# A change to a kernel

A Trainium2 kernel in Tile for eight cores. Each change is traced through the code before it is run; then its result is given, and at the end why.

## The inputs

From the reference program:

~~~python
D_MODEL = 1024
BATCH = 1
SEQ = 512
DEPTH = 2
CHUNK = 64
EPS = 1e-6
D_RNN = 1536
RNN_BLOCKS = 16
BLOCK_W = D_RNN // RNN_BLOCKS
CONV_WIDTH = 4
LRU_C = 8.0
HEAD_DIM = 64
N_Q_HEADS = D_MODEL // HEAD_DIM
N_KV_HEADS = 2
GROUP = N_Q_HEADS // N_KV_HEADS
WINDOW = 128
WINDOW_CHUNKS = WINDOW // CHUNK
KEYS_PER_BLOCK = WINDOW_CHUNKS * CHUNK
NEG_INF = -1e30
D_FF = ((8 * D_MODEL // 3 + 255) // 256) * 256
kernel_name = "yoco_rglru_swa_sink_alibi_sandwich"
_drawn_inputs = setup_float32
def setup_float32(seed: int = 0) -> dict:
    key = jax.random.key(0)
    ks = jax.random.split(key, 24)
    n_a = DEPTH // 2
    n_b = DEPTH - n_a
    f32 = jnp.float32
    nrm = lambda k, shape, fan: jax.random.normal(k, shape, f32) * fan ** -0.5
    gain = lambda k, shape: 1.0 + 0.05 * jax.random.normal(k, shape, f32)
    a0 = jax.random.uniform(ks[9], (n_a, D_RNN), f32, 0.9, 0.999)
    sig = a0 ** (1.0 / LRU_C)
    return {
        "x": jax.random.normal(ks[0], (BATCH, SEQ, D_MODEL), f32),
        "a_w_in": nrm(ks[1], (n_a, D_MODEL, 2 * D_RNN), D_MODEL),
        "a_conv_w": nrm(ks[2], (n_a, CONV_WIDTH, D_RNN), CONV_WIDTH),
        "a_conv_b": 0.01 * jax.random.normal(ks[3], (n_a, D_RNN), f32),
        "a_w_rg": nrm(ks[4], (n_a, RNN_BLOCKS, BLOCK_W, BLOCK_W), BLOCK_W),
        "a_b_rg": 0.01 * jax.random.normal(ks[5], (n_a, RNN_BLOCKS, BLOCK_W), f32),
        "a_w_ig": nrm(ks[6], (n_a, RNN_BLOCKS, BLOCK_W, BLOCK_W), BLOCK_W),
        "a_b_ig": 0.01 * jax.random.normal(ks[7], (n_a, RNN_BLOCKS, BLOCK_W), f32),
        "a_lam": jnp.log(sig / (1.0 - sig)),
        "a_w_out": nrm(ks[8], (n_a, D_RNN, D_MODEL), D_RNN),
        "kv_norm": gain(ks[10], (D_MODEL,)),
        "w_kv": nrm(ks[11], (D_MODEL, 2 * N_KV_HEADS * HEAD_DIM), D_MODEL),
        "b_w_q": nrm(ks[12], (n_b, D_MODEL, N_Q_HEADS * HEAD_DIM), D_MODEL),
        "b_sinks": jax.random.normal(ks[13], (n_b, N_Q_HEADS), f32),
        "b_w_o": nrm(ks[14], (n_b, N_Q_HEADS * HEAD_DIM, D_MODEL), N_Q_HEADS * HEAD_DIM),
        "ffn_w_gu": nrm(ks[15], (DEPTH, D_MODEL, 2 * D_FF), D_MODEL),
        "ffn_w_down": nrm(ks[16], (DEPTH, D_FF, D_MODEL), D_FF),
        "mix_pre": gain(ks[17], (DEPTH, D_MODEL)),
        "mix_post": gain(ks[18], (DEPTH, D_MODEL)),
        "ffn_pre": gain(ks[19], (DEPTH, D_MODEL)),
        "ffn_post": gain(ks[20], (DEPTH, D_MODEL)),
    }
def setup_float32(seed=0):
    import zlib
    import numpy as np
    out = dict(_drawn_inputs(seed))
    spreads = {}
    factors = {'a_b_rg': 23.658, 'a_b_ig': 8.0}
    for name, (base, spread) in spreads.items():
        noise = np.random.default_rng([zlib.crc32(name.encode()), seed]).standard_normal(out[name].shape)
        drawn = base * np.exp(spread * noise) if base else spread * noise
        out[name] = __import__('jax').numpy.asarray(drawn.astype(out[name].dtype))
    for name, factor in factors.items():
        out[name] = (out[name] * factor).astype(out[name].dtype)
    return out
def setup_inputs():
    return {k: jnp.asarray(v).astype(jnp.bfloat16) for k, v in setup_float32(0).items()}
~~~

## The kernel

This version passes the check below. Parts that the changes do not touch are left out, as marked.

~~~python
import math
import concourse.bass as bass
from concourse import mybir
from concourse.masks import make_identity
BF = mybir.dt.bfloat16
F32 = mybir.dt.float32
I32 = mybir.dt.int32
AF = mybir.ActivationFunctionType
OP = mybir.AluOpType
AX = mybir.AxisListType
GROUPS = [list(range(8))]
C3 = ("core_a", "core_b", "hbm")
D = 1024
S = 512
DT = 8
FF = 352
FW = [128, 128, 96]
# ... lines 18 to 29 stand in the diff
    return {
        "a_conv_w": (None, None, C3),
        "a_conv_b": (None, C3),
        "a_w_rg": (None, C3, None, None),
        "a_b_rg": (None, C3, None),
        "a_w_ig": (None, C3, None, None),
        "a_b_ig": (None, C3, None),
        "a_lam": (None, C3),
        "a_w_out": (None, C3, None),
        "b_w_q": (None, None, C3),
        "b_sinks": (None, C3),
# ... lines 41 to 49 left out
class Task:
    __slots__ = ("eng", "cost", "lat", "fn", "deps", "bufs", "aset", "succ", "prio", "left", "ready", "seq", "dma", "bonus", "start", "dur", "tag", "pick", "hook")
class Schedule:
    LAT = {"PE": 0.26, "ACT": 0.18, "DVE": 0.16, "POOL": 0.15, "SP": 0.0, "NIL": 0.0}
    def __init__(self):
        self.tasks, self.bonus, self.tag = [], 0.0, None
    def op(self, eng, cost, fn, deps=(), bufs=(), lat=None, aset=None, dma=0.0):
        k = Task()
        k.pick = k.hook = None
        cost = dict.fromkeys(eng, cost) if not isinstance(cost, dict) else cost
        eng = list(cost)
        k.dma, k.bonus, k.tag = dma, self.bonus, self.tag
        k.eng, k.cost, k.fn, k.bufs, k.aset = eng, cost, fn, list(bufs), aset
        k.lat = lat
        k.deps = [d for d in deps if d is not None]
        k.succ, k.seq = [], len(self.tasks)
        for d in k.deps:
            d.succ.append(k)
        for b in k.bufs:
            b.users.append(k)
        self.tasks.append(k)
        return k
    def after(self, k, deps):
        for d in deps:
            if d not in k.deps:
                k.deps.append(d)
                d.succ.append(k)
    def run(self, issue):
        order, left = [], {k: len(k.succ) for k in self.tasks}
        stack = [k for k in self.tasks if not left[k]]
        while stack:
            k = stack.pop()
            order.append(k)
            for d in k.deps:
                left[d] -= 1
                if not left[d]:
                    stack.append(d)
        for k in order:
            k.prio = min(c + (self.LAT[g] if k.lat is None else k.lat) for g, c in k.cost.items()) + k.dma + max((s.prio for s in k.succ), default=0.0)
        for k in self.tasks:
            k.left, k.ready = len(k.deps), 0.0
# ... lines 91 to 97 stand in the diff
        while todo:
            for item in [e for e in ends if e[0] <= now + 1e-9]:
                ends.remove(item)
                for b in item[1].bufs:
                    b.left -= 1
                    if not b.left and b.tag:
                        taken[b.tag] -= 1
            started = True
            while started:
                started = False
                best = None
                at = {g: max(v, now) for g, v in free.items()}
                order = [(k.prio + k.bonus - (SWITCH if len(k.cost) == 1 and k.aset and aset and k.aset != aset else 0.0), -k.seq, k)
                         for k in avail if k.ready <= now + 1e-9]
                for _, _, k in sorted(order, reverse=True):
                    need = {}
                    for b in k.bufs:
# ... lines 115 to 120 stand in the diff
                        best = (0.0, k, e)
                        break
                    at[e] += k.cost[e]
                if best:
                    started = True
                    _, k, e = best
                    avail.remove(k)
                    for b in k.bufs:
                        if b.tile is None:
                            if b.tag:
                                taken[b.tag] = taken.get(b.tag, 0) + 1
                            b.tile = b.pool.tile(b.shape, b.dtype, name=b.tag, tag=b.tag)
                    dur = k.cost[e]
                    lat = self.LAT[e] if k.lat is None else k.lat
                    if e == "ACT" and k.aset and k.aset != aset:
                        issue_set(k.aset)
                        aset = k.aset
                        dur += 1.3
                    k.start, k.dur = now, dur
                    if k.hook:
                        k.hook(e)
                    issue(k, e)
                    free[e] = now + dur
                    end = now + dur + lat
# ... lines 145 to 150 stand in the diff
                        s.left -= 1
                        s.ready = max(s.ready, end)
                        if not s.left:
                            avail.append(s)
            if free["ACT"] <= now + 1e-9:
                soon = [k for k in avail if k.ready > now + 1e-9 and k.aset and len(k.cost) == 1 and k.cost.get("ACT")]
                soon = min(soon, key=lambda k: k.ready, default=None)
                if soon is not None and soon.aset != aset:
                    issue_set(soon.aset)
                    aset = soon.aset
                    free["ACT"] = now + 1.3
            times = [v for v in free.values() if v > now + 1e-9] + [e[0] for e in ends if e[0] > now + 1e-9]
            times += [k.ready for k in avail if k.ready > now + 1e-9]
# ... lines 164 to 166 left out
            now = min(times)
        self.end = now
SLOTS = {}
issue_set = None
def kernel(tc, ins, outs):
    global issue_set
    nc = tc.nc
    out = outs[0]
    V, A, P, TE, SP = nc.vector, nc.scalar, nc.gpsimd, nc.tensor, nc.sync
    SC = Schedule()
    SLOTS.clear()
    issue_set = A.preload_act_table_set
    cpool = tc.sbuf_pool(name="const", bufs=1)
    wpool = tc.sbuf_pool(name="work", bufs=1)
    ps = tc.psum_pool(name="ps", bufs=1)
    with cpool as cp, wpool as wp, ps as pp:
        def buf(tag, shape, dtype, slots=2, pool=None):
            SLOTS[tag] = slots
            return Buf(_Slots(pool or wp, slots), tag, slots, shape, dtype)
        class _Slots:
            def __init__(self, pool, n):
                self.pool, self.n = pool, n
            def tile(self, shape, dtype, name, tag):
                return self.pool.tile(shape, dtype, name=name, tag=tag, bufs=self.n)
        def pmm(shape):
            return buf("mm", shape, F32, 4, pp)
        def pst():
            return buf("st", [128, TMAX // 2], F32, 2, pp)
        def ptr(shape, dtype=BF):
            return buf("tr", shape, dtype, 2, pp)
        def pe(n, cols):
            return n * max(0.054, cols / 1950.0 + 0.003)
        def act(n, psum=True):
            return (n + (61 if psum else 112)) / 1200.0
        def dve(n, fast=1):
            return (n / fast + 66) / 960.0
        def ew(n, pool=True):
            c = {"DVE": dve(n)}
            if pool:
                c["POOL"] = (2.37 * n + 40) / 960.0
            return c
        def eng_of(e):
            return P if e == "POOL" else V
# ... lines 210 to 218 stand in the diff
        def load(q, o, i, us, gate=None, after=()):
# ... lines 220 to 256 stand in the diff
        w_dn = [cp.tile([128, 3, D], BF, name=f"w_dn{l}") for l in range(2)]
        wqr = cp.tile([128, DT, 128], BF, name="wqr")
        wkvr = cp.tile([128, DT, 2, 64], BF, name="wkvr")
        wkv = cp.tile([128, DT, 128], BF, name="wkv")
        wq = cp.tile([128, DT, 128], BF, name="wq")
        wo = cp.tile([128, D], BF, name="wo")
        l_gu, l_dn, l_q, l_kv, l_o, l_out = [[], []], [[], []], [], [], [], []
        def load_out(after):
            l_out.append(load("SP", w_out[:], ins["a_w_out"][0].rearrange("(n c) d -> c n d", c=96), 1.2, lambda: w_out[0:1, 0, 0:1], after))
        def load_ffn(l, *after):
            after = list(after) + [[]] * 6
            for o, base in ((0, 0), (FF, 2816)):
                for k in (0, 4) if l else (0,):
                    kk = 4 if l else 8
                    l_gu[l].append(load("SP", w_gu[l][:, k:k + kk, o:o + FF],
                                        ins["ffn_w_gu"][l, 128 * k:128 * (k + kk), bass.ds(pid * FF + base, FF)].rearrange("(k p) c -> p k c", p=128), 0.275 * kk,
                                        lambda o=o, k=k: w_gu[l][0:1, k, o:o + 1], after.pop(0)))
            l_dn[l].append(load("SP", w_dn[l][:, 0:2, :], ins["ffn_w_down"][l, 0:256, :].rearrange("(k p) d -> p k d", p=128), 1.6,
                                lambda: w_dn[l][0:1, 0, 0:1], after.pop(0)))
            l_dn[l].append(load("SP", w_dn[l][0:96, 2, :], ins["ffn_w_down"][l, 256:352, :], 0.6, lambda: w_dn[l][0:1, 2, 0:1], after.pop(0)))
        def load_att(after):
            kvh = pid // 4
            for i, base in ((0, 0), (1, 128)):
                l_kv.append(load("SP", wkvr[:, :, i, :],
                                 ins["w_kv"][:, bass.ds(kvh * 64 + base, 64)].rearrange("(k p) c -> p k c", p=128), 0.73,
                                 lambda i=i: wkvr[0:1, 0, i, 0:1], after))
            l_q.append(load("SP", wqr[:], ins["b_w_q"][0].rearrange("(k p) c -> p k c", p=128), 1.46, lambda: wqr[0:1, 0, 0:1], after))
            l_o.append(load("SP", wo[:], ins["b_w_o"][0], 0.76, lambda: wo[0:1, 0:1], after))
        ident = cp.tile([128, 128], BF, name="ident")
        make_identity(nc, ident[:])
        ones = cp.tile([128, 128], BF, name="ones")
        V.memset(ones[:], 1.0 / D)
        tiny = cp.tile([128, 1], F32, name="tiny")
# ... lines 290 to 295 stand in the diff
        slp = cp.tile([128, 16], F32, name="slp")
        P.iota(slp[:], pattern=[[1, 16]], base=1, channel_multiplier=0, allow_small_or_imprecise_dtypes=True)
        kvT = cp.tile([128, 64 + S], BF, name="kvT")
        P.memset(kvT[:, 0:64], 0.0)
# ... lines 300 to 308 stand in the diff
        res = cp.tile([64, 8, D], BF, name="res")
        eps = cp.tile([128, TMAX // 8], BF, name="eps")
        epsf = cp.tile([128, TMAX // 8], F32, name="epsf")
        V.memset(epsf[:], 1e-6 * D / 64)
        V.tensor_copy(eps[:], epsf[:])
        V.tensor_tensor(out=epsf[64:128], in0=epsf[64:128], in1=eps[64:128], op=OP.subtract)
        V.tensor_copy(eps[64:128], epsf[64:128])
        hn_a = cp.tile([128, DT, S], BF, name="hn_a")
        gT = cp.tile([128, 72], F32, name="gT")
        h = cp.tile([128, DT, 64], F32, name="h")
        parT = cp.tile([96, 2, 5], F32, name="parT")
# ... lines 320 to 324 left out
        sl2 = cp.tile([128, 2], F32, name="sl2")
        sink = cp.tile([128, 1], F32, name="sink")
        nsink = cp.tile([128, 1], F32, name="nsink")
        bias = cp.tile([128, 2, 128], F32, name="bias")
        identf = cp.tile([128, 128], F32, name="identf")
        MIX_PRE, MIX_POST, FFN_PRE, FFN_POST, KVN = 0, 2, 4, 6, 8
        def gain(v, n):
            return gT[:, v * 8:(v + 1) * 8].unsqueeze(2).to_broadcast([128, DT, n])
        xp = ptr([128, DT, 64])
        def f():
            for k in range(DT):
# ... lines 336 to 344 stand in the diff
                TE.transpose(pt[:, b, 0:5], par[:, b * 96:(b + 1) * 96], ident[0:5, 0:5])
        tk = SC.op(["PE"], 0.1, lambda e: f2(), l_par, bufs=[pt])
        t_par = SC.op(["DVE"], dve(16), lambda e: V.tensor_copy(parT[:], pt[:, :, 0:5]), [tk], [pt])
        def f3(e, b, k):
            if e == "ACT":
# ... lines 350 to 356 stand in the diff
            V.tensor_tensor(out=e2[:], in0=lam, in1=e1[:], op=OP.min)
        tk = SC.op(["DVE"], 0.3, lambda e: f4(), [t_par])
        tk = SC.op(["ACT"], 0.12, lambda e: A.activation(e2[:], e2[:], AF.Exp), [tk], aset=SET_LNEXP)
        tk = SC.op(["ACT"], 0.12, lambda e: A.activation(e2[:], e2[:], AF.Ln, bias=one1[0:96, :]), [tk], aset=SET_LNEXP)
        t_slp = SC.op(["ACT"], 0.12, lambda e: A.activation(slp[:], slp[:], AF.Exp, scale=-0.5 * math.log(2.0)), aset=SET_LNEXP)
        def f5():
            V.tensor_scalar_max(e1[:], e1[:], 0.0)
            V.tensor_add(e2[:], e2[:], e1[:])
            V.tensor_scalar_mul(sp4[:], e2[:], 4.0)
        t_sp = SC.op(["DVE"], 0.7, lambda e: f5(), [tk])
        sp_ = ptr([128, 2], F32)
        tk = SC.op(["PE"], 0.1, lambda e: TE.matmul(sp_[:], ones[0:1, :], snk[:], start=True, stop=True), [l_snk], [sp_])
        t_snb = SC.op(["DVE"], 0.1, lambda e: V.tensor_scalar_mul(snb[:], sp_[:], float(D)), [tk], [sp_])
        def f7():
            for i in range(2):
                hh = slice(64 * i, 64 * i + 64)
                P.tensor_copy(sink[hh, :], snb[hh, i:i + 1])
                P.tensor_scalar(out=bias[hh, 1, :], in0=nd[hh, :], scalar1=sl2[hh, i:i + 1], scalar2=-1.0, op0=OP.mult, op1=OP.mult)
            P.tensor_scalar(out=nsink[:], in0=sink[:], scalar1=-1.0, scalar2=None, op0=OP.mult)
            P.memset(bias[:, 0, 0:64], -1e30)
            P.tensor_copy(bias[:, 0, 64:128], bias[:, 1, 64:128])
            P.tensor_copy(identf[:], ident[:])
        t_nd = SC.op(["ACT"], 0.2, lambda e: A.activation(nd[:], dist[:], AF.Abs))
        t_sl = SC.op(["DVE"], 0.08, lambda e: V.tensor_copy(sl2[:], slp[:, bass.ds(vpid * 2, 2)]), [t_slp])
        t_bias = SC.op(["POOL"], 1.5, lambda e: f7(), [t_sl, t_snb, t_nd])
# ... lines 382 to 391 left out
        def rstd(j, src, deps, bufs, psum=False):
            t = PIECES[j] // 8
            sq = buf("sq", [128, DT, TMAX // 8], BF, 3)
            def square(e):
                if e == "ACT":
                    A.activation(sq[:, :, 0:t], src(), AF.Square)
                else:
                    V.tensor_tensor(out=sq[:, :, 0:t], in0=src(), in1=src(), op=OP.mult)
            tk = SC.op(None, {"ACT": act(8 * t, False)} if psum else {"ACT": act(8 * t, False), "DVE": dve(8 * t)}, square, deps, [sq] + bufs)
# ... lines 401 to 410 left out
            tk = SC.op(["DVE"], dve(4 * t), lambda e: V.tensor_reduce(out=X(), in_=st[:, 0:4 * t].rearrange("p (k i) -> p i k", k=4), axis=AX.X, op=OP.add), [tk], [st, xv])
            steps = []
            def first(e):
                if e == "DVE":
                    V.tensor_scalar(out=Y().bitcast(I32), in0=X().bitcast(I32), scalar1=-0.5, scalar2=float(0x5f3759df), op0=OP.mult, op1=OP.add)
                    return
                A.activation(U(), X(), AF.Ln)
            def chosen(e):
                if e == "DVE":
                    return
                steps[0].cost, steps[0].aset = {"ACT": act(t, False)}, SET_LNEXP
                for q in steps[1:]:
                    q.cost = {"NIL": 0.0}
            def exp_or_square(e):
                if e == "ACT":
                    A.activation(Y(), U(), AF.Exp, scale=-0.5)
                else:
                    V.tensor_tensor(out=U(), in0=Y(), in1=Y(), op=OP.mult)
            def on_dve(fn):
                return lambda e: fn() if e == "DVE" else None
            tk = SC.op(None, {"DVE": dve(t), "ACT": act(t, False)}, first, [tk], [xv, y, u], aset=SET_LNEXP)
            tk.hook = chosen
            tk.pick = lambda g, aset: 1.75 if g == "DVE" else ACT_RSTD + (0.0 if aset == SET_LNEXP else 1e3)
            for i in range(2):
                tk = SC.op(["DVE"], dve(t), exp_or_square if i == 0 else on_dve(lambda: V.tensor_tensor(out=U(), in0=Y(), in1=Y(), op=OP.mult)), [tk], [y, u])
                steps.append(tk)
                tk = SC.op(["DVE"], dve(t), on_dve(lambda: V.scalar_tensor_tensor(out=U(), in0=U(), scalar=-0.5, in1=X(), op0=OP.mult, op1=OP.mult)), [tk], [xv, u])
                steps.append(tk)
                tk = SC.op(["DVE"], dve(t), on_dve(lambda: V.scalar_tensor_tensor(out=Y(), in0=U(), scalar=1.5, in1=Y(), op0=OP.add, op1=OP.mult)), [tk], [y, u])
                steps.append(tk)
            return y, tk
        def bc(r, t):
            return r[:, 0:t].unsqueeze(1).to_broadcast([128, DT, t])
        def hview(j):
            return h[:, :, OFF[j] // 8:(OFF[j] + PIECES[j]) // 8]
        def pre_norm(j, gv, deps):
            t = PIECES[j] // 8
            snd = buf("snd", [128, DT * TMAX // 8], BF, 3)
            sv = lambda: snd[:, 0:DT * t].rearrange("p (k i) -> p k i", k=DT)
            r, tk = rstd(j, lambda: hview(j), deps, [])
            if gv is None:
                tk = SC.op(None, ew(8 * t), lambda e: eng_of(e).tensor_tensor(out=sv(), in0=hview(j), in1=bc(r, t), op=OP.mult), [tk], [snd, r])
            else:
                hg = buf("hg", [128, DT, TMAX // 8], F32, 3)
                t2 = SC.op(None, ew(8 * t), lambda e: eng_of(e).tensor_tensor(out=hg[:, :, 0:t], in0=hview(j), in1=gain(gv, t), op=OP.mult), list(deps) + [t_g], [hg])
                tk = SC.op(None, ew(8 * t), lambda e: eng_of(e).tensor_tensor(out=sv(), in0=hg[:, :, 0:t], in1=bc(r, t), op=OP.mult), [tk, t2], [snd, r, hg])
            tk = SC.op(["POOL"], 0.3, lambda e: all_gather(ex_hn[j][:], snd[:, 0:DT * t]), [tk], [snd], lat=0.3, dma=1.46 * t / 32)
            return ex_hn[j], [tk]
# ... lines 459 to 479 stand in the diff
                        TE.transpose(xp[:, k, :], xs[:, k * 128:(k + 1) * 128], ident[:])
                tk = SC.op(["PE"], pe(8, 128), ftx, [tk], [xs, xp])
                done.append([copy_op(lambda i=i, k0=k0: hn_a[:, k0:k0 + 4, 128 * i:128 * i + 128], lambda k0=k0, xp=xp: xp[:, k0:k0 + 4, :],
                                     512, [tk], [xp]) for k0 in (0, 4)])
            return done
        def post_norm(j, gv, tk, on_pe):
            t = PIECES[j] // 8
            mix = pmm([128, DT * TMAX // 8]) if on_pe else buf("mx", [128, DT * TMAX // 8], F32, 3)
            def mm():
                for r in range(8):
                    TE.matmul(mix[:, 0:DT * t], ident[:], ex_rs[j][:, r, :], start=(r == 0), stop=(r == 7))
            if on_pe:
                tk = SC.op(["PE"], pe(8, 8 * t), lambda e: mm(), [tk], [mix])
            else:
                s4 = buf("s4", [128, 4, DT * TMAX // 8], BF, 2)
                s2 = buf("s2", [128, 2, DT * TMAX // 8], F32, 2)
                n = DT * t
                tk = SC.op(["DVE"], dve(4 * n, 2), lambda e: V.tensor_tensor(out=s4[:, :, 0:n], in0=ex_rs[j][:, 0:4, :], in1=ex_rs[j][:, 4:8, :], op=OP.add), [tk], [s4])
                tk = SC.op(["DVE"], dve(2 * n), lambda e: V.tensor_tensor(out=s2[:, :, 0:n], in0=s4[:, 0:2, 0:n], in1=s4[:, 2:4, 0:n], op=OP.add), [tk], [s4, s2])
                tk = SC.op(["DVE"], dve(n), lambda e: V.tensor_tensor(out=mix[:, 0:n], in0=s2[:, 0, 0:n], in1=s2[:, 1, 0:n], op=OP.add), [tk], [s2, mix])
            m3 = lambda: mix[:, 0:DT * t].rearrange("p (k i) -> p k i", k=DT)
            mg = buf("mg", [128, DT, TMAX // 8], F32, 3)
            t2 = SC.op(["DVE"], dve(8 * t), lambda e: V.tensor_tensor(out=mg[:, :, 0:t], in0=m3(), in1=gain(gv, t), op=OP.mult), [tk, t_g], [mix, mg])
            r, tk = rstd(j, m3, [tk], [mix], on_pe)
            tk = SC.op(None, ew(8 * t), lambda e: eng_of(e).tensor_tensor(out=mg[:, :, 0:t], in0=mg[:, :, 0:t], in1=bc(r, t), op=OP.mult), [tk, t2], [mg, r])
            return SC.op(None, ew(8 * t), lambda e: eng_of(e).tensor_add(hview(j), hview(j), mg[:, :, 0:t]), [tk, t_h], [mg])
        def copy_op(o, i, n, deps, bufs, engs=("DVE", "ACT")):
            return SC.op(None, {g: act(n) if g == "ACT" else (n + 130) / 960.0 for g in engs},
                         lambda e: A.copy(o(), i()) if e == "ACT" else V.tensor_copy(o(), i()), deps, bufs, lat=0.2)
        def out_proj(j, parts, deps, bufs):
            T = PIECES[j]
            t = T // 8
            snd = buf("part", [128, 8, DT * TMAX // 8], BF, 3)
            sv = lambda: snd[:, :, 0:DT * t].rearrange("p s (k i) -> p k s i", k=DT)
            cps = []
            for d0 in range(0, DT, 2):
                acc = pmm([128, 2, 256])
                def mm(e, d0=d0, acc=acc):
                    for i in range(2):
                        for n, (lhs, rhs) in enumerate(parts):
                            TE.matmul(acc[:, i, 0:T], lhs(d0 + i), rhs(), start=(n == 0), stop=(n == len(parts) - 1))
                tk = SC.op(["PE"], pe(2 * len(parts), T), mm, deps, [acc] + bufs)
                cps.append(copy_op(lambda d0=d0: sv()[:, d0:d0 + 2], lambda acc=acc: acc[:, :, 0:T].rearrange("p k (s i) -> p k s i", s=8),
                                   2 * T, [tk], [acc, snd]))
            return SC.op(["POOL"], 0.3, lambda e: all_to_all(ex_rs[j][:], snd[:, :, 0:DT * t]), cps, [snd], lat=0.3, dma=1.46 * t / 32)
        def rhs_of(hn, j, k):
            if hn is hn_a:
                return hn_a[:, k, OFF[j]:OFF[j] + PIECES[j]]
            return hn[:].rearrange("p r (k i) -> p r k i", k=DT)[:, :, k, :]
        def mm8(o, lhs, hn, j):
            for k in range(DT):
                TE.matmul(o, lhs(k), rhs_of(hn, j, k), start=(k == 0), stop=(k == DT - 1))
        prev = {"scan": None, "xbr": None, "k": None}
        in_set, lns = {}, []
        def rglru(j, hn, t_hn):
            T, c0 = PIECES[j], OFF[j]
            group = SETS[j]
            ended = [n for n in (group - 1,) if n >= 0]
            mine = [in_set.setdefault((group, q), []) for q in range(2)]
            px, pg, pc = (pmm([96, 2, 256]) for _ in range(3))
            xc = xca[:, :, c0:c0 + T]
            th = buf("th", [96, 2, 2, TMAX], F32, 3)
# ... lines 542 to 548 stand in the diff
                    for k in range(4):
                        q = 97 if k == 3 else 96
                        TE.matmul(pc[:, b, 0:T], diag[0:q, b, k, :], xbr[0:q, b, c0 + k:c0 + k + T], start=(k == 0), stop=(k == 3))
# ... lines 552 to 558 stand in the diff
                pr = pmm([96, 2, 256])
                def mg(e, w=w, pr=pr):
                    for b in range(2):
                        TE.matmul(pr[:, b, 0:T], w_g[:, w, b, :], xc[:, b, :], start=True, stop=True)
                tk = SC.op(["PE"], pe(2, T), mg, [t_xc] + l_g + l_b, [pr])
                t_th.append(SC.op(["ACT"], act(2 * T), lambda e, w=w, pr=pr: A.activation(th[:, w, :, 0:T], pr[:, :, 0:T], AF.Tanh, scale=0.5), [tk] + [q for n in ended for q in in_set[n, 1]], [pr, th], aset=SET_GELU))
            t_z = SC.op(["DVE"], dve(2 * T), lambda e: V.scalar_tensor_tensor(
                out=tz[:, :, 0:T], in0=th[:, 0, :, 0:T], scalar=1.0, in1=sp4[:].unsqueeze(2).to_broadcast([96, 2, T]), op0=OP.add, op1=OP.mult), [t_th[0], t_sp], [th, tz])
            tk = SC.op(["ACT"], act(2 * T, False), lambda e: A.activation(a2[:, :, 0:T], tz[:, :, 0:T], AF.Tanh, scale=0.5), [t_z], [tz, a2], aset=SET_GELU)
            mine[0].extend([t_gl, tk] + t_th)
            t_a = SC.op(["ACT"], act(2 * T, False), lambda e: A.activation(a[:, :, 0:T], tz[:, :, 0:T], AF.Exp, scale=-1.0), [t_z], [tz, a], aset=SET_LNEXP)
            tk = SC.op(["ACT"], act(2 * T, False), lambda e: A.activation(a2[:, :, 0:T], a2[:, :, 0:T], AF.Ln, scale=0.25, bias=tiny[0:96, :]), [tk], [a2], aset=SET_LNEXP)
            tk = SC.op(["ACT"], act(2 * T, False), lambda e: A.activation(a2[:, :, 0:T], a2[:, :, 0:T], AF.Exp, scale=0.5), [tk], [a2], aset=SET_LNEXP)
            mine[1].extend([t_a, tk])
            lns.append((group, [t_a, tk]))
            tk = SC.op(["DVE"], dve(2 * T), lambda e: V.scalar_tensor_tensor(out=a2[:, :, 0:T], in0=a[:, :, 0:T], scalar=1.0, in1=a2[:, :, 0:T], op0=OP.add, op1=OP.mult), [tk, t_a], [a, a2])
            t_ix = SC.op(["DVE"], dve(2 * T), lambda e: V.scalar_tensor_tensor(out=ix[:, :, 0:T], in0=th[:, 1, :, 0:T], scalar=1.0, in1=xc[0:96], op0=OP.add, op1=OP.mult), [t_th[1]], [th, ix])
            tk = SC.op(None, ew(2 * T), lambda e: eng_of(e).tensor_tensor(out=ix[:, :, 0:T], in0=ix[:, :, 0:T], in1=a2[:, :, 0:T], op=OP.mult), [tk, t_ix], [ix, a2])
            def scan(e):
                for b in range(2):
                    V.tensor_tensor_scan(out=hs[:, b, c0:c0 + T], data0=a[:, b, 0:T], data1=ix[:, b, 0:T],
                                         initial=(0.0 if j == 0 else hs[:, b, c0 - 1:c0]), op0=OP.mult, op1=OP.add)
            tk = SC.op(["DVE"], 2 * (2 * T + 110) / 960, scan, [tk, prev["scan"]], [a, ix])
            prev["scan"] = tk
            tk = SC.op(None, ew(2 * T), lambda e: eng_of(e).tensor_tensor(out=y[:, :, 0:T], in0=hs[:, :, c0:c0 + T], in1=gl[:, :, 0:T], op=OP.mult), [tk, t_gl], [y, gl])
            return out_proj(j, [(lambda d, b=b: w_out[:, b, d * 128:(d + 1) * 128], lambda b=b: y[:, b, 0:T]) for b in range(2)], [tk] + l_out, [y])
        def ffn(l, j, hn, t_hn):
            T = PIECES[j]
            ac = buf("act", [128, 3, TMAX], BF, 3)
            done = []
            for m in range(3):
                mw = FW[m]
                gu = pmm([128, 2, 256])
                sl = buf("sl", [128, TMAX], BF, 2)
                tks = [SC.op(["PE"], pe(8, T), lambda e, i=i, m=m, mw=mw, gu=gu: mm8(gu[0:mw, i, 0:T], lambda k: w_gu[l][:, k, i * FF + m * 128:i * FF + m * 128 + mw], hn, j),
                             t_hn + l_gu[l], [gu]) for i in range(2)]
                tk = SC.op(["ACT"], act(T), lambda e, mw=mw, gu=gu, sl=sl: A.activation(sl[0:mw, 0:T], gu[0:mw, 0, 0:T], AF.Silu), tks, [gu, sl], aset=SET_SILU)
                done.append(SC.op(["DVE"], dve(T), lambda e, m=m, mw=mw, gu=gu, sl=sl: V.tensor_tensor(out=ac[0:mw, m, 0:T], in0=sl[0:mw, 0:T], in1=gu[0:mw, 1, 0:T], op=OP.mult), [tk], [gu, sl, ac]))
            return out_proj(j, [(lambda d, m=m: w_dn[l][0:FW[m], m, d * 128:(d + 1) * 128], lambda m=m: ac[0:FW[m], m, 0:T]) for m in range(3)], done + l_dn[l], [ac])
        t_wq, t_wkv = [], []
        def scale_att():
            def gk(v, k0, shape):
                g = gT[:, v * 8 + k0:v * 8 + k0 + 4]
                return g.unsqueeze(2).to_broadcast(shape)
            for k0 in (0, 4):
                t_wq.append(SC.op(None, ew(512), lambda e, k0=k0: eng_of(e).tensor_tensor(
                    out=wq[:, k0:k0 + 4, :], in0=wqr[:, k0:k0 + 4, :], in1=gk(MIX_PRE + 1, k0, [128, 4, 128]), op=OP.mult), [t_g] + l_q))
                t_wkv.append(SC.op(None, ew(512), lambda e, k0=k0: eng_of(e).tensor_tensor(
                    out=wkv[:, k0:k0 + 4, :], in0=wkvr[:, k0:k0 + 4].rearrange("p k a c -> p k (a c)"), in1=gk(KVN, k0, [128, 4, 128]), op=OP.mult), [t_g] + l_kv))
        def attention(j, hn, t_hn):
# ... lines 609 to 637 left out
            nm, den, es = (buf(q, [128, 4], F32, 3) for q in ("nm", "den", "es"))
# ... lines 639 to 647 left out
            tk = SC.op(["DVE"], dve(n * 128), lambda e: V.tensor_reduce(out=nm[:, 0:n], in_=s[:, 0:n, :], axis=AX.X, op=OP.max, negate=True), [tk], [s, nm])
            t_m = SC.op(["DVE"], dve(4), lambda e: V.tensor_scalar_min(nm[:, 0:n], nm[:, 0:n], nsink[:]), [tk], [nm])
            ex = [SC.op(["ACT"], act(128, False) + 0.2, lambda e, c=c: A.activation(p[:, c, :], s[:, c, :], AF.Exp, bias=nm[:, c:c + 1], accum_out=den[:, c:c + 1]), [t_m], [p, s, nm, den], aset=SET_LNEXP) for c in range(n)]
            t_es = SC.op(["ACT"], 0.2, lambda e: A.activation(es[:, 0:n], nm[:, 0:n], AF.Exp, bias=sink[:]), [t_m], [nm, es], aset=SET_LNEXP)
            tk = SC.op(["DVE"], dve(4), lambda e: V.tensor_add(den[:, 0:n], den[:, 0:n], es[:, 0:n]), ex + [t_es], [den, es])
            tk = SC.op(["DVE"], dve(32), lambda e: V.reciprocal(den[:, 0:n], den[:, 0:n]), [tk], [den])
            tk = SC.op(["DVE"], dve(n * 128), lambda e: V.tensor_tensor(out=pn[:, 0:n], in0=p[:, 0:n], in1=den[:, 0:n].unsqueeze(2).to_broadcast([128, n, 128]), op=OP.mult), [tk], [p, den, pn])
# ... lines 655 to 672 left out
        SC.bonus = 10.0
        tiles = first_norm()
        hns = [(hn_a, [tk for i in range(OFF[j] // 128, (OFF[j] + PIECES[j] - 1) // 128 + 1) for tk in tiles[i]]) for j in range(NP)]
        SC.bonus = 0.0
# ... lines 677 to 719 left out
        with tc.manual_schedule():
            with tc.collective(replica_groups=GROUPS, shared_outs=[q[:] for q in ex_hn + ex_rs + [res]], sems=9 * NP) as cc:
                SC.run(lambda k, e: k.fn(e))
        print("planned", SC.end)
~~~

## The check

Each version is built for the chip and then run in the instruction-level simulator with its race detector on. The run must end, and the outputs must be finite and agree with the reference within bounds. A version can fail by a data race, a semaphore race, a deadlock, NaN or inf, wrong values, a read of memory that it has not written, or a refusal by the build. The simulator fills memory that was never written with NaN and refuses most reads of bytes that still belong to an earlier tile. Tile gives a tile its slot at its first write; tiles of one tag take their slots in the order in which the code first writes them, while other ready work may be reordered; a deadlock over slots is found when the kernel is built.

## Change 1, to the kernel above

~~~diff
--- before.py
+++ after.py
@@ -18,12 +18,12 @@
 PIECES = [128, 128, 128, 128]
 OFF = [sum(PIECES[:j]) for j in range(len(PIECES))]
 NP = len(PIECES)
-LEAD = 5.07
-BONUS = {'t': 13.4, (0, 0): 12.76, (0, 1): 11.72, (0, 2): -5.32, (0, 3): -3.37, (1, 0): 8.93, (1, 1): 4.68, (1, 2): 2.67, (1, 3): -2.19, (2, 0): 9.95, (2, 1): 6.09, (2, 2): 1.03, (2, 3): -1.53, (3, 0): 3.95, (3, 1): -3.61, (3, 2): 14.87, (3, 3): -3.72}
-ACT_RSTD = 0.23
-SETS = (0, 1, 2, 3)
-SWITCH = 6.43
-PE_SUM = (True, True, False, False)
+LEAD = 0.41
+BONUS = {'t': 6.02, (0, 0): 8.0, (0, 1): 5.75, (0, 2): 1.64, (0, 3): 1.86, (1, 0): 4.85, (1, 1): 2.87, (1, 2): -5.18, (1, 3): -10.71, (2, 0): 40.93, (2, 1): -7.1, (2, 2): -0.97, (2, 3): 1.51, (3, 0): -5.58, (3, 1): -3.92, (3, 2): 49.57, (3, 3): -0.1}
+ACT_RSTD = 0.65
+SETS = (0, 0, 1, 1)
+SWITCH = 3.43
+PE_SUM = (True, False, True, False)
 TMAX = max(PIECES)
 SET_GELU, SET_LNEXP, SET_SILU = "gelu_apprx_tanh_and_others", "natural_log_exp_and_others", "silu_and_others"
 def input_shard_spec():
@@ -91,7 +91,8 @@
             for b in k.bufs:
                 b.left = len(b.users)
         free = {e: 0.0 for e in ("PE", "ACT", "DVE", "POOL", "SP", "NIL")}
-        taken, aset, now, dma_free = {}, None, 0.0, 0.0
+        issue_set(SET_LNEXP)
+        taken, aset, now, dma_free, lanes = {}, SET_LNEXP, 0.0, 0.0, []
         avail = [k for k in self.tasks if not k.left]
         ends = []
         todo = len(self.tasks)
@@ -115,6 +116,8 @@
                         if b.tile is None and b.tag:
                             need[b.tag] = need.get(b.tag, 0) + 1
                     if any(taken.get(g, 0) + n > SLOTS[g] for g, n in need.items()):
+                        continue
+                    if k.dma and k.eng[0] in ("SP", "ACT") and len(lanes) > 7 and lanes[-8] > now + 1e-9:
                         continue
                     e = min(k.cost, key=lambda g: at[g] + (k.pick(g, aset) if k.pick else k.cost[g] + (0.0 if k.lat is not None else self.LAT[g])))
                     if at[e] <= now + 1e-9:
@@ -145,6 +148,8 @@
                     if k.dma:
                         dma_free = max(dma_free, now + dur + 0.6) + k.dma
                         end = dma_free + lat
+                        if k.eng[0] != "POOL":
+                            lanes.append(end)
                     ends.append((end, k))
                     todo -= 1
                     for s in k.succ:
@@ -210,9 +215,10 @@
         x = ins["x"]
         xt = cp.tile([128, 4, D], BF, name="xt")
         SP.dma_start(out=xt[:, 0, :], in_=x[0, 0:128, :])
-        l_xt = [SC.op(["SP"], 0.7, lambda e: None, dma=0.8, lat=1.5)]
+        SC.bonus = 1e5
+        l_xt = [SC.op(["SP"], 0.4, lambda e: None, dma=0.8, lat=1.5)]
         pid = SP.partition_id()
-        SC.bonus = 1e3
+        SC.bonus = 1e4
         SC.op(["SP"], 1.0, lambda e: None)
         SC.bonus = 0.0
         vpid = V.partition_id()
@@ -220,37 +226,45 @@
             g = []
             if after:
                 g = [SC.op(["POOL"], 0.07, lambda e: P.memset(gate(), 0.0), after)]
-            return SC.op([q], 0.6 if q == "SP" else 0.4, lambda e: (SP if q == "SP" else A).dma_start(out=o, in_=i), g, dma=us, lat=1.5)
+            return SC.op([q], 0.6, lambda e: (SP if q == "SP" else A).dma_start(out=o, in_=i), g, dma=us, lat=1.5)
         xn = cp.tile([64, D], BF, name="xn")
-        l_x = []
-        for j in range(NP):
-            t, o = PIECES[j] // 8, OFF[j] // 8
-            l_x.append(load("SP", xn[o:o + t, :], x[0, bass.ds(pid * t + OFF[j], t), :], 0.13))
-        gn = cp.tile([72, 128], BF, name="gn")
+        gn = cp.tile([56, 128], BF, name="gn")
         par = cp.tile([5, 192], BF, name="par")
         w_g = cp.tile([97, 2, 2, 96], BF, name="w_g")
         diag = cp.tile([97, 2, 4, 96], BF, name="diag")
         snk = cp.tile([1, 2], BF, name="snk")
-        gb = cp.tile([128, D], BF, name="gb")
-        l_gb = load("ACT", gb[:], ins["mix_pre"][0:1, :].to_broadcast([128, D]), 0.8)
-        l_gn = []
-        for i, nm in enumerate(["mix_pre", "mix_post", "ffn_pre", "ffn_post"]):
-            l_gn.append(load("ACT", gn[16 * i:16 * i + 16, :], ins[nm][:, :].rearrange("l (k p) -> (l k) p", p=128), 0.03))
-        l_gn.append(load("ACT", gn[64:72, :], ins["kv_norm"][:].rearrange("(k p) -> k p", p=128), 0.03))
+        gn0 = cp.tile([16, 128], BF, name="gn0")
         w_in = cp.tile([128, DT, 384], BF, name="w_in")
         wi = ins["a_w_in"]
-        l_in = [load("SP", w_in[:, :, o:o + 192], wi[0, :, bass.ds(pid * 192 + base, 192)].rearrange("(k p) c -> p k c", p=128), 2.2)
-                for o, base in ((192, 1536), (0, 0))]
-        l_par = [load("ACT", o, i, 0.02) for o, i in (
-            (par[0:4, :], ins["a_conv_w"][0, :, :]),
-            (par[4:5, :], ins["a_lam"][0:1, :]))]
-        l_b = [load("ACT", o, i, 0.02) for o, i in (
-            (diag[96:97, :, 3, :], ins["a_conv_b"][0:1, :].rearrange("a (n c) -> a n c", c=96)),
-            (w_g[96:97, 0], ins["a_b_rg"][:, :, :]),
-            (w_g[96:97, 1], ins["a_b_ig"][:, :, :]))]
-        l_xt += [load("SP", xt[:, i, :], x[0, 128 * i:128 * i + 128, :], 0.8) for i in range(1, 4)]
-        l_g = [load("SP", w_g[0:96, 0], ins["a_w_rg"][0].rearrange("n c d -> c n d"), 0.2),
-               load("SP", w_g[0:96, 1], ins["a_w_ig"][0].rearrange("n c d -> c n d"), 0.2)]
+        def gains(nm):
+            return ins[nm][:, :].rearrange("l (k p) -> (l k) p", p=128)
+        def first_loads(q, args):
+            done = []
+            for n, a_ in enumerate(args):
+                SC.bonus = 1e3 - n
+                done.append(load(q, *a_))
+            SC.bonus = 0.0
+            return done
+        def xtile(i):
+            return xt[:, i, :], x[0, 128 * i:128 * i + 128, :], 0.8
+        t_x1, l_g0, *l_par, l_cb = first_loads("ACT", [
+            xtile(1),
+            (gn0[:], gains("mix_pre"), 0.03),
+            (par[0:4, :], ins["a_conv_w"][0, :, :], 0.02),
+            (par[4:5, :], ins["a_lam"][0:1, :], 0.02),
+            (diag[96:97, :, 3, :], ins["a_conv_b"][0:1, :].rearrange("a (n c) -> a n c", c=96), 0.02)])
+        *l_in, t_x2, t_x3, l_br, l_bi, l_gr, l_gi = first_loads("SP", [
+            (w_in[:, :, o:o + 192], wi[0, :, bass.ds(pid * 192 + base, 192)].rearrange("(k p) c -> p k c", p=128), 2.2) for o, base in ((192, 1536), (0, 0))] + [
+            xtile(2), xtile(3),
+            (w_g[96:97, 0], ins["a_b_rg"][:, :, :], 0.02),
+            (w_g[96:97, 1], ins["a_b_ig"][:, :, :], 0.02),
+            (w_g[0:96, 0], ins["a_w_rg"][0].rearrange("n c d -> c n d"), 0.2),
+            (w_g[0:96, 1], ins["a_w_ig"][0].rearrange("n c d -> c n d"), 0.2)])
+        l_xt += [t_x1, t_x2, t_x3]
+        l_b, l_g = [l_cb, l_br, l_bi], [l_gr, l_gi]
+        l_gn = [load("SP", gn[16 * i:16 * i + 16, :], gains(nm), 0.03) for i, nm in enumerate(["mix_post", "ffn_pre", "ffn_post"])]
+        l_gn.append(load("SP", gn[48:56, :], ins["kv_norm"][:].rearrange("(k p) -> k p", p=128), 0.03))
+        l_x = [load("SP", xn[OFF[j] // 8:(OFF[j] + PIECES[j]) // 8, :], x[0, bass.ds(pid * (PIECES[j] // 8) + OFF[j], PIECES[j] // 8), :], 0.13) for j in range(NP)]
         l_snk = load("SP", snk[:], ins["b_sinks"][0:1, :], 0.02)
         w_out = cp.tile([96, 2, D], BF, name="w_out")
         w_gu = [cp.tile([128, DT, 2 * FF], BF, name=f"w_gu{l}") for l in range(2)]
@@ -290,6 +304,8 @@
         V.memset(tiny[:], 1e-18)
         one1 = cp.tile([128, 1], F32, name="one1")
         V.memset(one1[:], 1.0)
+        eps1 = cp.tile([128, 1], F32, name="eps1")
+        V.memset(eps1[:], 1e-6)
         dist = cp.tile([128, 128], F32, name="dist")
         P.iota(dist[0:64, :], pattern=[[-1, 128]], base=64, channel_multiplier=1, allow_small_or_imprecise_dtypes=True)
         P.iota(dist[64:128, :], pattern=[[-1, 128]], base=64, channel_multiplier=1, allow_small_or_imprecise_dtypes=True)
@@ -300,9 +316,9 @@
         qz = cp.tile([64, S // 64, 2, 64], BF, name="qz")
         xbr = cp.tile([97, 2, 3 + S], BF, name="xbr")
         P.memset(xbr[0:96, :, 0:3], 0.0)
-        P.memset(xbr[96:97], 1.0)
+        V.memset(xbr[96:97], 1.0)
         xca = cp.tile([97, 2, S], BF, name="xca")
-        P.memset(xca[96:97], 1.0)
+        V.memset(xca[96:97], 1.0)
         snb = cp.tile([128, 2], F32, name="snb")
         ex_hn = [cp.tile([128, 8, DT * PIECES[j] // 8], BF, name=f"ex_hn{j}") for j in range(NP)]
         ex_rs = [cp.tile([128, 8, DT * PIECES[j] // 8], BF, name=f"ex_rs{j}") for j in range(NP)]
@@ -336,9 +352,23 @@
                 TE.transpose(xp[:, k, :], xn[:, k * 128:(k + 1) * 128], ident[0:64, 0:64])
         tk = SC.op(["PE"], 0.5, lambda e: f(), l_x, bufs=[xp])
         t_h = SC.op(None, {"DVE": 0.67, "ACT": act(512)}, lambda e: A.copy(h[:], xp[:]) if e == "ACT" else V.tensor_copy(h[:], xp[:]), [tk], [xp])
-        gp = ptr([128, 72])
-        tk = SC.op(["PE"], 0.1, lambda e: TE.transpose(gp[:], gn[:], ident[0:72, 0:72]), l_gn, bufs=[gp])
-        t_g = SC.op(["DVE"], dve(72), lambda e: V.tensor_copy(gT[:], gp[:]), [tk], [gp])
+        gp0, gp = ptr([128, 16]), ptr([128, 56])
+        tk = SC.op(["PE"], 0.1, lambda e: TE.transpose(gp0[:], gn0[:], ident[0:16, 0:16]), [l_g0], bufs=[gp0])
+        t_g0 = SC.op(["DVE"], dve(16), lambda e: V.tensor_copy(gT[:, 0:16], gp0[:]), [tk], [gp0])
+        tk = SC.op(["PE"], 0.1, lambda e: TE.transpose(gp[:], gn[:], ident[0:56, 0:56]), l_gn, bufs=[gp])
+        t_g = SC.op(["DVE"], dve(56), lambda e: V.tensor_copy(gT[:, 16:72], gp[:]), [tk], [gp])
+        t_in = []
+        for o, t_l in zip((192, 0), l_in):
+            t_in.append([])
+            for k0 in range(0, DT, 2):
+                def scale_in(e, o=o, k0=k0):
+                    for k in (k0, k0 + 1):
+                        w_, g_ = w_in[:, k, o:o + 192], gT[:, k:k + 1]
+                        if e == "ACT":
+                            A.mul(w_, w_, g_)
+                        else:
+                            eng_of(e).tensor_scalar(out=w_, in0=w_, scalar1=g_, scalar2=None, op0=OP.mult)
+                t_in[-1].append(SC.op(None, {"DVE": 0.26, "ACT": 0.56, "POOL": 0.75}, scale_in, [t_l, t_g0]))
         pt = ptr([96, 2, 6])
         def f2():
             for b in range(2):
@@ -350,7 +380,7 @@
                 A.mul(diag[0:96, b, k, :], ident[0:96, 0:96], parT[:, b, k:k + 1])
             else:
                 eng_of(e).tensor_scalar(out=diag[0:96, b, k, :], in0=ident[0:96, 0:96], scalar1=parT[:, b, k:k + 1], scalar2=None, op0=OP.mult)
-        t_diag = [SC.op(None, {"DVE": 0.15, "ACT": 0.27, "POOL": 0.2}, lambda e, b=b, k=k: f3(e, b, k), [t_par]) for b in range(2) for k in range(4)]
+        t_diag = [SC.op(None, {"DVE": 0.15, "ACT": 0.27, "POOL": 0.49}, lambda e, b=b, k=k: f3(e, b, k), [t_par]) for b in range(2) for k in range(4)]
         lam = parT[:, :, 4]
         def f4():
             V.tensor_scalar_mul(e1[:], lam, -1.0)
@@ -459,21 +489,24 @@
         def first_norm():
             done = []
             for i in range(4):
-                junk = buf("junk", [128, D], BF, 1)
+                junk = buf("junk", [128, D], BF, 2)
                 st4 = buf("st4", [128, 4], F32, 4)
                 xs = buf("xs", [128, D], BF, 2)
-                xg = buf("xg", [128, D], BF, 2)
-                tk = SC.op(["ACT"], act(D, False), lambda e, i=i, junk=junk, st4=st4: A.activation(
-                    junk[:], xt[:, i, :], AF.Square, accum_out=st4[:, 0:1]), [l_xt[i]], [junk, st4])
+                def square(e, i=i, junk=junk, st4=st4):
+                    if e == "ACT":
+                        A.activation(junk[:], xt[:, i, :], AF.Square, scale=1.0 / 32, accum_out=st4[:, 0:1])
+                    else:
+                        V.scalar_tensor_tensor(out=junk[:], in0=xt[:, i, :], scalar=1.0 / D, in1=xt[:, i, :], op0=OP.mult, op1=OP.mult, accum_out=st4[:, 0:1])
+                tk = SC.op(None, {"ACT": act(D, False) + 0.09, "DVE": dve(D) + 0.1}, square, [l_xt[i]], [junk, st4])
                 c = lambda q, st4=st4: st4[:, q:q + 1]
-                tk = SC.op(["DVE"], 0.07, lambda e, c=c: V.tensor_scalar(out=c(1), in0=c(0), scalar1=1.0 / D, scalar2=1e-6, op0=OP.mult, op1=OP.add), [tk], [st4])
-                tk = SC.op(["DVE"], 0.07, lambda e, c=c: V.tensor_scalar(out=c(2).bitcast(I32), in0=c(1).bitcast(I32), scalar1=-0.5, scalar2=float(0x5f3759df), op0=OP.mult, op1=OP.add), [tk], [st4])
-                for _ in range(2):
-                    tk = SC.op(["DVE"], 0.07, lambda e, c=c: V.tensor_tensor(out=c(3), in0=c(2), in1=c(2), op=OP.mult), [tk], [st4])
-                    tk = SC.op(["DVE"], 0.07, lambda e, c=c: V.scalar_tensor_tensor(out=c(3), in0=c(3), scalar=-0.5, in1=c(1), op0=OP.mult, op1=OP.mult), [tk], [st4])
-                    tk = SC.op(["DVE"], 0.07, lambda e, c=c: V.scalar_tensor_tensor(out=c(2), in0=c(3), scalar=1.5, in1=c(2), op0=OP.add, op1=OP.mult), [tk], [st4])
-                t_xg = SC.op(["POOL"], 2.4, lambda e, i=i, xg=xg: P.tensor_tensor(out=xg[:], in0=xt[:, i, :], in1=gb[:], op=OP.mult), [l_xt[i], l_gb], [xg])
-                tk = SC.op(["DVE"], dve(D, 2), lambda e, xs=xs, xg=xg, c=c: V.tensor_scalar_mul(xs[:], xg[:], c(2)), [tk, t_xg], [st4, xs, xg])
+                tk = SC.op(["ACT"], 0.1, lambda e, c=c: A.activation(c(1), c(0), AF.Ln, bias=eps1[:]), [tk], [st4], aset=SET_LNEXP)
+                tk = SC.op(["ACT"], 0.1, lambda e, c=c: A.activation(c(2), c(1), AF.Exp, scale=-0.5), [tk], [st4], aset=SET_LNEXP)
+                def fx(e, i=i, xs=xs, c=c):
+                    if e == "ACT":
+                        A.mul(xs[:], xt[:, i, :], c(2))
+                    else:
+                        V.tensor_scalar_mul(xs[:], xt[:, i, :], c(2))
+                tk = SC.op(None, {"DVE": 0.4, "ACT": act(D, False)}, fx, [tk], [st4, xs])
                 xp = ptr([128, DT, 128])
                 def ftx(e, xs=xs, xp=xp):
                     for k in range(DT):
@@ -542,7 +575,7 @@
             gl = buf("gl", [96, 2, TMAX], BF, 3)
             tz, a, a2, ix = (buf(n, [96, 2, TMAX], F32, 3) for n in ("tz", "a", "a2", "ix"))
             y = buf("yy", [96, 2, TMAX], BF, 3)
-            tks = [SC.op(["PE"], pe(8, T), lambda e, b=b: mm8(px[:, b, 0:T], lambda k: w_in[:, k, 192 + 96 * b:288 + 96 * b], hn, j), t_hn + l_in, [px]) for b in range(2)]
+            tks = [SC.op(["PE"], pe(8, T), lambda e, b=b: mm8(px[:, b, 0:T], lambda k: w_in[:, k, 192 + 96 * b:288 + 96 * b], hn, j), t_hn + t_in[0], [px]) for b in range(2)]
             t_x = copy_op(lambda: xbr[0:96, :, 3 + c0:3 + c0 + T], lambda: px[:, :, 0:T], 2 * T, tks, [px])
             def conv(e):
                 for b in range(2):
@@ -552,7 +585,7 @@
             tk = SC.op(["PE"], pe(8, T), conv, [t_x, prev["xbr"]] + t_diag + l_b, [pc])
             prev["xbr"] = t_x
             t_xc = copy_op(lambda: xc[0:96], lambda: pc[:, :, 0:T], 2 * T, [tk], [pc])
-            tks = [SC.op(["PE"], pe(8, T), lambda e, b=b: mm8(pg[:, b, 0:T], lambda k: w_in[:, k, 96 * b:96 * b + 96], hn, j), t_hn + l_in, [pg]) for b in range(2)]
+            tks = [SC.op(["PE"], pe(8, T), lambda e, b=b: mm8(pg[:, b, 0:T], lambda k: w_in[:, k, 96 * b:96 * b + 96], hn, j), t_hn + t_in[1], [pg]) for b in range(2)]
             t_gl = SC.op(["ACT"], act(2 * T), lambda e: A.activation(gl[:, :, 0:T], pg[:, :, 0:T], AF.Gelu_apprx_tanh), tks + [q for n in ended for q in in_set[n, 1]], [pg, gl], aset=SET_GELU)
             t_th = []
             for w in range(2):
~~~

### Trace

1. The diff in order, without judgement.
   - Tuning constants: `SETS` becomes (0,0,1,1) and `PE_SUM` (True,False,True,False); weights change.
   - `run`: `issue_set(SET_LNEXP)` first, `aset` starts there, and a `lanes` list limits SP/ACT loads.
   - Loads: `gb` goes, `gn` shrinks to 56 rows, `gn0` [16,128] is new, and loads are reordered over SP and ACT.
   - `eps1` is added. The two row-96 memsets move to Vector.
   - `gT` is filled in two parts through `gp0` and `gp`, and `scale_in` multiplies `w_in` in place.
   - The POOL cost of `t_diag` changes.
   - `first_norm`: square on ACT or DVE, Ln/Exp for rstd, `xg` dropped, `junk` at 2 slots.
   - `rglru`: `l_in` becomes `t_in[0]` and `t_in[1]`.

2. Do the unpackings line up? The ACT list has 5 entries: `xtile(1)`, `gn0`, two `par` rows, conv bias. `t_x1, l_g0, *l_par, l_cb` gives `l_par` two tasks. The SP list has 2+2+2+2 = 8. `*l_in, t_x2, t_x3, l_br, l_bi, l_gr, l_gi` leaves two for `l_in`, halves 192 then 0. `l_xt` has four entries in tile order. `l_b` has three and `l_g` two, as their users expect. Each tuple is (o, i, us), matching `load(q, o, i, us, ...)`.

3. Who writes `gT`? `gn0` rows 0..15 are `mix_pre` as (l k), so `gT[:, 0:16]` holds layer 0 in columns 0..7 and layer 1 in 8..15. `gn` rows 0:16, 16:32, 32:48 are `mix_post`, `ffn_pre`, `ffn_post`, and 48:56 is `kv_norm`. Copied to `gT[:, 16:72]`, they start at columns 16, 32, 48, 64, that is 8 times `MIX_POST` 2, `FFN_PRE` 4, `FFN_POST` 6, `KVN` 8. All 56 rows are loaded before the transpose, through `l_gn`. Identity slices 16x16 and 56x56 fit the inputs, and both bf16 output counts are even.

4. Can a reader of `gT[:, 8:16]` run before `t_g0`? `scale_att` reads `MIX_PRE+1`, columns 8..15, with deps `[t_g] + l_q`, and `t_g` no longer covers those columns. The `gn0` load carries bonus 999 as the second ACT load, while `l_gn` sits on SP at bonus 0 behind eight loads with bonuses near 1000. `t_g0` heads a long chain (`scale_in`, `rglru`, everything after). The attention weights come through `load_att(after)`; the lines choosing `after` are left out. `wq` scaling additionally needs the 1.46 µs `b_w_q` transfer, issued after those. In the planned order the copy to columns 0:16 comes long before, though no explicit edge states it. A small residue of doubt remains.

5. The folded gain. Formerly `xs` = x·gain·rstd; now `xs` = x·rstd and `w_in[p, k, :]` is multiplied by `gT[p, k]`. `w_in` is loaded with "(k p) c -> p k c", so row p of block k is feature 128k+p, and `gT[p, k]` is gain 128k+p. For o=192, k0 = 0, 2, 4, 6 covers k = 0..7 over columns 192:384; for o=0, columns 0:192. Each element is scaled exactly once. `px` reads columns from 192 and waits on `t_in[0]`; `pg` reads columns from 0 and waits on `t_in[1]`. Layer A alone uses `hn_a` among the printed users. One extra bf16 rounding of the weight replaces the rounding of `xg`.

6. Operands of `scale_in`. `gT[:, k:k+1]` is a [128,1] fp32 pointer scalar in SBUF; `w_in` is SBUF bf16. POOL touches no PSUM here. `f3` uses the same ACT and Vector/POOL forms with a `parT` scalar, so the operand kind exists. Loop variables are bound as defaults `o=o, k0=k0`.

7. Are the new statistics right? ACT: Square(x/32) summed is sum(x²)/1024, the mean. DVE: (x·1/1024)·x with `accum_out`, also the mean if the accumulator sums. The accumulator is fp32 `st4[:, 0:1]`; only `junk` is bf16. The Trainium skill's Vector page describes accumulator outputs as a main instruction plus a read, but does not name this op's reduction; that is the residual build or value risk. Then Ln(c0 + 1e-6) and Exp(-0.5·) give rstd. Both functions are in `natural_log_exp_and_others`, the set the tasks name. `eps1` is memset on all 128 partitions before use as bias.

8. Closures and orders in `first_norm`. `square` and `fx` bind `i`, `junk`, `st4`, `xs` and `c` as defaults. `fx` reads `xt` after `tk`, a chain that starts at `l_xt[i]`. Removing `t_xg` removes only the wait for `gb`, which nobody printed reads now. Column 0 is written by the square, 1 by Ln, 2 by Exp; column 3 is unread. No NaN read follows.

9. Does the lane limit freeze the planner? A ninth SP/ACT load waits until `lanes[-8]` is past. That value was also appended as `ends` time, and `times` includes every future end, so `now` reaches it. `dma_free` only grows and these loads share lat 1.5, so `lanes` is ascending. With 8 entries the oldest is `lanes[-8]`; a middle load, say the fifteenth, waits for the seventh. It delays and never blocks.

10. `SETS` with group pairs. Pieces 0 and 1: `ended` is empty. Pieces 2 and 3: Gelu and gate Tanh wait for `in_set[0,1]`, which holds Exp and Ln tasks of pieces 0 and 1, registered earlier. Could `mm` fill first? Waiting tiles of pieces 2 and 3 may be `pg` and two `pr` each, six against 4 slots, while group 0 needs `pr`. That needs pieces 2 and 3 to overtake on PE. Their x tiles load third and fourth behind 4.4 µs of weights; tiles 0 and 1 load first, and bonuses favour pieces 0 and 1 (8.0 and 5.75 against 1.64 and 1.86). The `lns` edges and allocation remainder are left out. Nothing printed makes the overtaking happen.

11. `PE_SUM` exchanges stages 1 and 2 between two existing branches; `s4`, `s2` and `mx` are sized by `TMAX` 128, equal to every piece. No shape changes.

12. Memory. `gb` (2048 B per partition) and two `xg` slots (4096) go; a `junk` slot (2048), `gn0` (256) and `eps1` come. Space falls. `gp0` uses tag `tr` with 2 slots, so PSUM stays at 4+2+2 = 8 banks. Vector memsets at partition 96 write one row of `xbr` and `xca`, disjoint from data rows 0:96; bias rows of `diag` and `w_g` at 96 are still loaded and awaited through `l_b`.

13. Weighing. No fault is certain on printed lines. Remaining doubts are the DVE accumulator form, the implicit order of `t_g0` before attention scaling, and slot pressure in group 1. The riskiest new access is the in-place scaling of `w_in`, closed by deps `[t_l, t_g0]` and by `t_hn + t_in[0]` / `t_in[1]` on its readers. The forecast is a pass.

Verdict before the run: it passes the check (chance of passing: 83 in 100).

### Result

The version passed the check.

## Why change 1 passed

A near version read memory that it had not written, or went out of bounds:

~~~text
concourse.bass_interp.WorkerFailure: Worker process crashed during simulation: 1 (exit code 1), 2 (exit code 1), 3 (exit code 1), 4 (exit code 1), 5 (exit code 1), 6 (exit code 1), 7 (exit code 1), 8 (exit code 1)
Worker 1 raised ValueError: xn_109: access pattern [[16384, 4], [1, 16384]] at element offset 0, with 2-byte elements, spans bytes [0, 32768) of each partition, counted from the tensor's first byte there, but the tensor's bytes there are [0, 2048). On trn2 a run past the end does not wrap into the next partition: it lands on whatever is allocated after the tensor in the same one. Keep the access inside the tensor, or allocate one tensor that covers the whole range
[cut]
~~~

From that version to this one:

~~~diff
--- before.py
+++ after.py
@@ -19,10 +19,10 @@
 OFF = [sum(PIECES[:j]) for j in range(len(PIECES))]
 NP = len(PIECES)
-LEAD = 5.07
-BONUS = {'t': 13.4, (0, 0): 12.76, (0, 1): 11.72, (0, 2): -5.32, (0, 3): -3.37, (1, 0): 8.93, (1, 1): 4.68, (1, 2): 2.67, (1, 3): -2.19, (2, 0): 9.95, (2, 1): 6.09, (2, 2): 1.03, (2, 3): -1.53, (3, 0): 3.95, (3, 1): -3.61, (3, 2): 14.87, (3, 3): -3.72}
-ACT_RSTD = 0.23
-SETS = (0, 1, 2, 3)
-SWITCH = 6.43
-PE_SUM = (True, True, False, False)
+LEAD = 0.41
+BONUS = {'t': 6.02, (0, 0): 8.0, (0, 1): 5.75, (0, 2): 1.64, (0, 3): 1.86, (1, 0): 4.85, (1, 1): 2.87, (1, 2): -5.18, (1, 3): -10.71, (2, 0): 40.93, (2, 1): -7.1, (2, 2): -0.97, (2, 3): 1.51, (3, 0): -5.58, (3, 1): -3.92, (3, 2): 49.57, (3, 3): -0.1}
+ACT_RSTD = 0.65
+SETS = (0, 0, 1, 1)
+SWITCH = 3.43
+PE_SUM = (True, False, True, False)
 TMAX = max(PIECES)
 SET_GELU, SET_LNEXP, SET_SILU = "gelu_apprx_tanh_and_others", "natural_log_exp_and_others", "silu_and_others"
@@ -265,6 +265,5 @@
         l_gn = [load("SP", gn[16 * i:16 * i + 16, :], gains(nm), 0.03) for i, nm in enumerate(["mix_post", "ffn_pre", "ffn_post"])]
         l_gn.append(load("SP", gn[48:56, :], ins["kv_norm"][:].rearrange("(k p) -> k p", p=128), 0.03))
-        l_x = [load("SP", xn[:].rearrange("(j i) d -> j i d", j=NP),
-                    x[0].rearrange("(j q i) d -> q j i d", j=NP, q=8)[bass.ds(pid, 1)].rearrange("q j i d -> (q j) i d"), 0.4)]
+        l_x = [load("SP", xn[OFF[j] // 8:(OFF[j] + PIECES[j]) // 8, :], x[0, bass.ds(pid * (PIECES[j] // 8) + OFF[j], PIECES[j] // 8), :], 0.13) for j in range(NP)]
         l_snk = load("SP", snk[:], ins["b_sinks"][0:1, :], 0.02)
         w_out = cp.tile([96, 2, D], BF, name="w_out")
~~~

The place that could most easily have broken is the `xn` load. `xn` is `[64, D]` bf16: rows are the 64 partitions, each 2048 bytes. The near version loaded all pieces with one DMA whose destination was `xn[:].rearrange("(j i) d -> j i d", j=NP)`. With `NP` 4 this makes dim 0 count 4 with a step of 16 rows (16 × 1024 = 16384 elements), and the 16 rows inside a piece become a later dim, run together with d as 16384 contiguous elements.

The message shows exactly that: `[[16384, 4], [1, 16384]]`, bytes [0, 32768) against the tensor's [0, 2048). The rule, in the Trainium skill's SBUF and DMA pages, is that an operand's partitions come from dim 0 alone; a later dim runs along the same partition. The message states the consequence: a run past the end does not wrap into the next partition.

This version issues one load per piece into `xn[OFF[j] // 8:(OFF[j] + PIECES[j]) // 8, :]`. The slices are rows 0:16, 16:32, 32:48 and 48:64, each a plain partition slice with d inside. Together they write all 64 rows, and the transpose into `xp` depends on the whole list `l_x`. The sources are 16 DRAM rows from `pid * 16 + OFF[j]`, at most 7 × 16 + 384 + 16 = 512 = `SEQ`.

On a chip. No chip run of this version is shown, and a pass in the simulator leaves that open.

The trace in hindsight. The forecast was right, but no step examined the rewritten `l_x` load, where the near version failed; step 1 says only "loads are reordered".

Step 10 is false in saying that `in_set[0,1]` "holds Exp and Ln tasks": `mine[1].extend([t_a, tk])` runs after `tk` has become the second Exp, so the list holds the two Exp tasks of each piece, and the Ln is only upstream of one of them. Its "six against 4 slots" is the demand of pieces 2 and 3; the plan skips a task when `taken` would exceed `SLOTS`, so at most four tiles are held, which would still fill the tag. Its overtaking argument is a guess, and the remaining lines are left out.

Step 4 rested partly on left-out lines. The pass settles, for the simulator, the doubts over the order of `t_g0` before `scale_att` and over slot pressure. It settles the DVE accumulator only if the plan gave at least one `square` to DVE, which is not shown.

To carry over. When a change rewrites or merges SBUF loads, write out the SBUF side's access pattern and check that every partition step sits in dim 0 and the rest stays within one partition's bytes.
